# A change to a kernel

A Trainium2 kernel in Tile for eight cores. Each change is traced through the code before it is run; then its result is given, and at the end why.

## The inputs

From the reference program:

~~~python
D_MODEL = 1024
BATCH = 1
SEQ = 1024
DEPTH = 1
GRID_W = 64
CTX_LEN = 256
EPS = 1e-6
GLA_HEADS = 4
GLA_DK = 64
GLA_DV = 128
GLA_QK = GLA_HEADS * GLA_DK
GLA_V = GLA_HEADS * GLA_DV
GLA_RANK = 16
GLA_TAU = 16.0
GLA_CHUNK = 64
FNET_GROUPS = 4
FNET_GD = 64
FNET_W = FNET_GROUPS * FNET_GD
RG_HEADS = 4
RG_HD = 64
RG_W = RG_HEADS * RG_HD
RG_C = 8.0
CONV_W = 4
CONV_LEFT = 1
MIX_W = GLA_V + FNET_W + RG_W
D_FF = -(-8 * D_MODEL // (3 * 256)) * 256
OFF_K = GLA_QK
OFF_V = OFF_K + GLA_QK
OFF_DEC = OFF_V + GLA_V
OFF_OG = OFF_DEC + 2 * GLA_RANK
OFF_F = OFF_OG + GLA_V
OFF_RX = OFF_F + FNET_W
OFF_RG = OFF_RX + RG_W
N_IN = OFF_RG + RG_W
IN_SPLITS = (OFF_K, OFF_V, OFF_DEC, OFF_OG, OFF_F, OFF_RX, OFF_RG)
kernel_name = 'hybrid_gla_fnet_rglru_prefix_dit'
_drawn_inputs = setup_float32
def setup_float32(seed: int = 0) -> dict:
    key = jax.random.key(0)
    ks = jax.random.split(key, 26)
    D = D_MODEL
    def nrm(k, shape, s):
        return jax.random.normal(k, shape, jnp.float32) * s
    u = jax.random.uniform(ks[19], (DEPTH, 2, RG_W), jnp.float32, 0.9, 0.999)
    p = u ** (1.0 / RG_C)
    rg_lam = jnp.log(p) - jnp.log1p(-p)
    return {
        'x': nrm(ks[0], (BATCH, SEQ, D), 1.0),
        'c': nrm(ks[1], (BATCH, D), 1.0),
        'ctx': nrm(ks[2], (BATCH, CTX_LEN, D), 1.0),
        'c_ctx': nrm(ks[3], (D,), 1.0),
        'w_ada': nrm(ks[4], (DEPTH, D, 6 * D), D ** -0.5),
        'b_ada': nrm(ks[5], (DEPTH, 6 * D), 0.01),
        'g_pre_mix': 1.0 + nrm(ks[6], (DEPTH, D), 0.05),
        'g_post_mix': 1.0 + nrm(ks[7], (DEPTH, D), 0.05),
        'g_pre_ffn': 1.0 + nrm(ks[8], (DEPTH, D), 0.05),
        'g_post_ffn': 1.0 + nrm(ks[9], (DEPTH, D), 0.05),
        'w_in': nrm(ks[10], (DEPTH, D, N_IN), D ** -0.5),
        'w_dec': nrm(ks[11], (DEPTH, 2, GLA_RANK, GLA_QK), GLA_RANK ** -0.5),
        'b_dec': nrm(ks[12], (DEPTH, 2, GLA_QK), 0.1),
        'g_gla': 1.0 + nrm(ks[13], (DEPTH, GLA_DV), 0.05),
        'w_conv': nrm(ks[14], (DEPTH, CONV_W, RG_W), CONV_W ** -0.5),
        'b_conv': nrm(ks[15], (DEPTH, RG_W), 0.01),
        'w_rg_a': nrm(ks[16], (DEPTH, 2, RG_HEADS, RG_HD, RG_HD), RG_HD ** -0.5),
        'b_rg_a': nrm(ks[17], (DEPTH, 2, RG_W), 0.01),
        'w_rg_x': nrm(ks[18], (DEPTH, 2, RG_HEADS, RG_HD, RG_HD), RG_HD ** -0.5),
        'b_rg_x': nrm(ks[20], (DEPTH, 2, RG_W), 0.01),
        'rg_lam': rg_lam,
        'w_out': nrm(ks[21], (DEPTH, MIX_W, D), MIX_W ** -0.5),
        'w_ffn_gate': nrm(ks[22], (DEPTH, D, D_FF), D ** -0.5),
        'w_ffn_up': nrm(ks[23], (DEPTH, D, D_FF), D ** -0.5),
        'w_ffn_down': nrm(ks[24], (DEPTH, D_FF, D), D_FF ** -0.5),
    }
def setup_float32(seed=0):
    import zlib
    import numpy as np
    out = dict(_drawn_inputs(seed))
    spreads = {}
    factors = {'ctx': 2.971,
     'b_ada': 2.997,
     'b_dec': 6.745,
     'g_gla': 8.0,
     'b_conv': 5.612,
     'b_rg_a': 64.0,
     'b_rg_x': 64.0}
    for name, (base, spread) in spreads.items():
        noise = np.random.default_rng([zlib.crc32(name.encode()), seed]).standard_normal(out[name].shape)
        drawn = base * np.exp(spread * noise) if base else spread * noise
        out[name] = jnp.asarray(drawn.astype(out[name].dtype))
    for name, factor in factors.items():
        out[name] = (out[name] * factor).astype(out[name].dtype)
    return out
def setup_inputs():
    return {k: jnp.asarray(v).astype(jnp.bfloat16) for k, v in setup_float32(0).items()}
~~~

## The kernel

This version passes the check below. Parts that the changes do not touch are left out, as marked.

~~~python
import numpy as np
import ml_dtypes
from concourse import mybir
import concourse.bass as bass
from concourse.libnrt import PhysicalAddress, get_dma_mask_from_physical, logical_to_physical_core_id
DBG = None
BF = mybir.dt.bfloat16
F32 = mybir.dt.float32
U8 = mybir.dt.uint8
AF = mybir.ActivationFunctionType
OP = mybir.AluOpType
AB = ("core_a", "core_b")
GRP = [list(range(8))]
EPS = 1e-6
C_UI, C_UO, C_WI, C_WO, C_ON, C_CS, C_I2, C_N = 0, 130, 260, 388, 516, 644, 772, 900
C_J, C_SQ, C_SK = 0, 128, 256
def input_shard_spec():
    return {
        "x": (None, "hbm", None),
        "w_dec": (None, None, None, AB),
        "b_dec": (None, None, AB),
        "w_conv": (None, None, AB),
# ... lines 23 to 29 left out
def const_tables():
# ... lines 31 to 34 left out
    lo, hi = (t <= 63) * 1.0, (t >= 64) * 1.0
# ... lines 36 to 50 left out
    for half in range(2):
        hm[half, :, 0:128] = np.eye(128)[::-1] if half else np.eye(128)
        for o in range(5):
            j = o - 1 if half == 0 else 3 - o
            if 0 <= j < 4:
                hm[half, j, 128 + o] = 1
# ... lines 57 to 64 left out
    for r in range(8):
        half, h = r & 1, r >> 1
        tok = 128 * (7 - h if half else h) + np.arange(128)[None, :]
        for hf in range(2):
            for tt in range(4):
                s = 128 * tt + p
                s = 1023 - s if hf else s
                ang = 2 * np.pi * ((s * tok) % 1024) / 1024
                d[r, :, hf * 8 + tt * 2] = np.cos(ang) / 32
                d[r, :, hf * 8 + tt * 2 + 1] = -np.sin(ang) / 32
    bf = ml_dtypes.bfloat16
    return a.astype(bf), hm.astype(bf), b.astype(bf), d.reshape(8, 128, 2048).astype(bf)
class Mem:
    def __init__(self, pool, size):
        self.pool, self.size, self.live = pool, size, []
    def __call__(self, name, shape, dtype, s0, s1, at=None):
        n = int(np.prod(shape[1:])) * {BF: 2, F32: 4, U8: 1}[dtype]
        n = (n + 63) // 64 * 64
        off = 0
        for o, m, a, b in sorted(self.live):
            if a <= s1 and s0 <= b and off < o + m and o < off + n:
                off = o + m
        if at is not None:
            off = at
        assert off + n <= self.size, (name, off, n)
        self.live.append((off, n, s0, s1))
        return self.pool.tile(shape, dtype, name=name, tag=name, offset=off)
def kernel(tc, ins, outs):
    nc = tc.nc
    out = outs[0]
    NB0 = 5
    V, S, G, PE, SP = nc.vector, nc.scalar, nc.gpsimd, nc.tensor, nc.sync
    def act(o, i, f, scale=1.0, bias=0.0, **kw):
        S.activation(o, i, f, bias=bias, scale=scale, **kw)
    def dbg(name, ap):
        if DBG is not None:
            DBG(nc, name, ap)
    with tc.sbuf_pool(name="sb", bufs=1) as pool, tc.psum_pool(name="pp", bufs=8) as pp:
        T = Mem(pool, 192 * 1024 - 2048)
        def ps(shape, dtype=F32, name="ps"):
            return pp.tile(shape, dtype, name=name, tag="ps")
        def nosync(a, b):
            tc.add_manual_dep(a.ins, b.ins.name, mybir.DependencyInfo(mybir.DependencyClass.NoSync, mybir.DependencyReason.DATA), reason="order")
        def sync(a, b):
            tc.add_manual_dep(a.ins, b.ins.name, mybir.DependencyInfo(mybir.DependencyClass.Sync, mybir.DependencyReason.DATA), reason="paced")
        rA = T("rA", [16, 128], BF, 0, 1)
        rB = T("rB", [2, 128], BF, 0, 1)
        rC = T("rC", [8, 128], BF, 0, 1)
        rows2 = T("rows2", [29, 128], BF, 0, 4.5)
        wgu = [[T(f"w{j}{b}", [128, 8, 256], BF, 0, 7) for b in range(NB0)] for j in "gu"]
        wo = [T(f"wo{k}", [128, 1024], BF, 0, 6) for k in range(8)]
        idt = T("idt", [128, 128], BF, 0, 9)
        ct = T("ct", [128, C_N], BF, 0, 9)
        ctd = T("ctd", [128, 134], BF, 0, 1)
        ct2 = T("ct2", [128, 384], BF, 0, 4.5)
        dt_ = T("dt", [128, 16, 128], BF, 0, 6)
        cst = T("cst", [128, 5], F32, 0, 9)
        ones1 = T("ones1", [1, 128], BF, 0, 9)
        wa1 = T("wa1", [128, 8, 256], BF, 0, 1)
        xt = [T(f"xt{t}", [128, 1024], BF, 0, 1 + (t < 2)) for t in range(6)]
        wi = T("wi", [128, 8, 608], BF, 0, 3.2)
        wa2 = T("wa2", [128, 8, 512], BF, 0, 4)
        xo = T("xo", [128, 1024], BF, 0, 6)
        dn = T("dn", [97, 2, 64], BF, 0, 1)
        dw = T("dw", [97, 2, 64], BF, 0, 4.5)
        rgn = T("rgn", [64, 2, 2, 64], BF, 0, 1)
        rgw = T("rgw", [64, 2, 2, 64], BF, 0, 4.5)
        bn = T("bn", [1, 3, 2, 64], BF, 0, 1)
        bw = T("bw", [1, 3, 2, 64], BF, 0, 4.5)
        wcn = T("wcn", [5, 64], BF, 0, 1)
        mm1 = T("mm1", [128, 2, 2], F32, 0, 1)
        ev1 = T("ev1", [128, 8, 4], F32, 0, 4.5)
        lr = T("lr", [97, 768], BF, 0, 3.2)
        cnp, hnp, bnp, dnp = const_tables()
        idr = nc.inline_tensor(np.eye(128).astype(ml_dtypes.bfloat16), name="itab")
        cdr = nc.inline_tensor(cnp, name="ctab")
        hdr = nc.inline_tensor(hnp, name="htab")
        bdr = nc.inline_tensor(bnp, name="btab")
        ddr = nc.inline_tensor(dnp, name="dtab")
        S.dma_start(out=idt[:], in_=idr[:, :])
        S.preload_act_table_set("natural_log_exp_and_others")
        psp = SP.partition_id()
        pgp = G.partition_id()
        pdv = V.partition_id()
        S.dma_start(out=rA[0:8, :], in_=ins["c"][0, :].rearrange("(a p) -> a p", p=128))
        S.dma_start(out=rA[8:16, :], in_=ins["c_ctx"][:].rearrange("(a p) -> a p", p=128))
        S.dma_start(out=rC[:], in_=ins["g_pre_mix"][0, :].rearrange("(a p) -> a p", p=128))
        S.dma_start(out=ct[:], in_=cdr[:, :])
        S.dma_start(out=wcn[0:4, :], in_=ins["w_conv"][0, :, :])
        S.dma_start(out=wcn[4:5, :], in_=ins["b_conv"][:, :])
        hsp = psp % 2
        hsq = psp // 2
        paced = []
        def load_slow(o, i, depth=3, behind=None):
            d = SP.dma_start(out=o, in_=i)
            if behind is not None:
                sync(d, behind)
            if len(paced) >= depth:
                sync(d, paced[-depth])
            paced.append(d)
        def load_x(t):
            SP.dma_start(out=xt[2 + t][:], in_=ins["x"][0, bass.ds((hsp * (3 - 2 * t) + t) * 128, 128), :])
        def load_c(t, behind=None):
            load_slow(xt[t][:], ins["ctx"][0, bass.ds((hsp * (1 - 2 * t) + t) * 128, 128), :], behind=behind)
        def load_w(o, n, base, st):
            src = ins["w_in"][0, :, base:base + n] if st == 0 else ins["w_in"][0, :, bass.ds(hsq * st + base, n)]
            load_slow(wi[:, :, o:o + n], src.rearrange("(k p) f -> p k f", p=128))
        ffn_loads = []
        def add_ffn(b):
            for j, n in enumerate(("w_ffn_gate", "w_ffn_up")):
                for q in range(2):
                    ffn_loads.append((wgu[j][b][:, 4 * q:4 * q + 4, :],
                                      ins[n][0, 512 * q:512 * q + 512, 256 * b:256 * b + 256].rearrange("(k p) f -> p k f", p=128)))
        def emit(n, behind=None, depth=3):
            for o, i in ffn_loads[:n]:
                load_slow(o, i, depth, behind)
                behind = None
            del ffn_loads[:n]
        SP.dma_start(out=rB[:], in_=ins["b_ada"][0, bass.ds(psp * 256, 256)].rearrange("(a p) -> a p", p=128))
        SP.dma_start(out=wa1[:], in_=ins["w_ada"][0, :, bass.ds(psp * 256, 256)].rearrange("(k p) f -> p k f", p=128))
        load_x(0)
        SP.dma_start(out=ctd[:], in_=hdr[bass.ds(hsp, 1), :, :].rearrange("a p f -> p (a f)"))
        load_x(1)
        load_x(2)
        load_x(3)
        cm = tc.collective(replica_groups=GRP, shared_outs=[ev1[:]], sems=1)
        cc = cm.__enter__()
        V.memset(cst[:, 0:1], 1.0)
        V.memset(cst[:, 1:2], EPS)
        V.memset(cst[:, 2:3], 1.0 + 2.0 ** -22)
        V.memset(cst[:, 3:4], float(np.log(0.5)))
        G.memset(dn[64:97, :, :], 0.0)
        V.memset(ones1[:], 1.0)
        one_c, eps_c, tiny_c, lnh_c = cst[:, 0:1], cst[:, 1:2], cst[:, 2:3], cst[:, 3:4]
        G.dma_start(out=dn[64:80, 0, :], in_=ins["w_dec"][0, 0, :, :])
        G.dma_start(out=dn[80:96, 1, :], in_=ins["w_dec"][0, 1, :, :])
        G.dma_start(out=dn[96:97, :, :], in_=ins["b_dec"][:, :, :])
        G.dma_start(out=rgn[:, 0, :, :], in_=ins["w_rg_a"][0, :, 0, :, :].rearrange("d i o -> i d o"))
        G.dma_start(out=rgn[:, 1, :, :], in_=ins["w_rg_x"][0, :, 0, :, :].rearrange("d i o -> i d o"))
        S.dma_start(out=bn[:, 0, :, :], in_=ins["b_rg_a"][:, :, :])
        S.dma_start(out=bn[:, 1, :, :], in_=ins["b_rg_x"][:, :, :])
        S.dma_start(out=bn[:, 2, :, :], in_=ins["rg_lam"][:, :, :])
        V.memset(lr[96:97, :], 1.0)
        pm, idn = ctd[:, 0:128], idt[:]
        ET = mybir.EngineType
        with tc.manual_schedule(engines={ET.PE, ET.Activation, ET.DVE, ET.Pool}):
            rx = T("rx", [64, 8, 68], BF, 0, 3.2)
            rxc = T("rxc", [64, 260], BF, 0, 3.2)
            am = T("am", [128, 2, 4, 128], BF, 2, 4.5)
            V.memset(rx[:], 0.0)
            V.memset(rxc[:], 0.0)
            hgp = pgp % 2
            G.tensor_copy(cst[:, 4:5], cst[:, bass.ds(hgp, 1)])
            def warm(n):
                p = ps([128, 512])
                for _ in range(n):
                    PE.matmul(p[:], idn, ct[:, 0:512], start=True, stop=True, skip_group_check=True)
            prA = ps([128, 16], BF)
            PE.transpose(prA[:], rA[:], idn[0:16, 0:16])
            prm1 = T("prm1", [128, 10], F32, 0, 4.5)
            sgm = T("sgm", [128, 16], F32, 0, 1)
            scb = T("scb", [128, 2, 8], BF, 0, 4)
            tp = T("tp", [128, 6], F32, 0, 4.5)
            hT = T("hT", [128, 8, 768], BF, 1, 3.2)
            junk = T("junk", [128, 1024], BF, 1, 1)
            junk2 = T("junk2", [128, 1024], BF, 1, 1)
            dg = T("dg", [64, 5, 128], BF, 1, 3.2)
            sst = [T(f"ss{t}", [128, 2, 2], F32, 1, 1) for t in range(6)]
            sst[4] = sst[3]
            def square_a(t, c=0):
                act(junk[:], xt[t][:], AF.Square, accum_out=sst[t][:, 0, c:c + 1])
            def square_v(t, c=0):
                V.scalar_tensor_tensor(junk2[:], xt[t][:], 1.0, xt[t][:], OP.mult, OP.mult, accum_out=sst[t][:, 0, c:c + 1])
            def scales(t, n=1):
                ss = sst[t]
                act(ss[:, 1, 0:n], ss[:, 0, 0:n], AF.Ln, scale=1.0 / 1024, bias=eps_c)
                act(ss[:, 1, 0:n], ss[:, 1, 0:n], AF.Exp, scale=-0.5)
            def apply(t, c=0, E=V):
                E.tensor_scalar(xt[t][:], xt[t][:], sst[t][:, 1, c:c + 1], None, OP.mult)
            pxs = []
            def xposes(t):
                for k2 in range(4):
                    for q in range(2):
                        PE.transpose(pxs[k2][:, q, t * 128:t * 128 + 128], xt[2 + t][:, (2 * k2 + q) * 128:(2 * k2 + q) * 128 + 128], pm)
            V.tensor_scalar(sgm[:], prA[:], -1.0, 40.0, OP.mult, OP.min)
            act(sgm[:], sgm[:], AF.Exp)
            V.tensor_scalar(sgm[:], sgm[:], 1.0, None, OP.add)
            V.reciprocal(sgm[:], sgm[:])
            V.tensor_tensor(scb[:].rearrange("p a b -> p (a b)"), sgm[:], prA[:], OP.mult)
            warm(4)
            prB = ps([128, 10], BF)
            PE.transpose(prB[:, 0:2], rB[:], idn[0:2, 0:2])
            PE.transpose(prB[:, 2:10], rC[:], idn[0:8, 0:8])
            V.tensor_copy(prm1[:], prB[:])
            pm1 = ps([128, 2, 2])
            for b in range(2):
                for k in range(8):
                    PE.matmul(pm1[:, b, :], wa1[:, k, b * 128:b * 128 + 128], scb[:, :, k], start=(k == 0), stop=(k == 7),
                              skip_group_check=True)
            gate1 = V.tensor_tensor(mm1[:], pm1[:], prm1[:, 0:2].unsqueeze(2).to_broadcast([128, 2, 2]), OP.add)
            inc1 = cc.remote_dma_broadcast_einops(ev1[:], mm1[:].rearrange("p a b -> p (a b)"), remote_sem=cc.sems[0], repeat="R p f -> S p R f")
            load_c(0, behind=gate1)
            load_w(384, 64, 1824, 64)
            load_w(448, 32, 1024, 0)
            load_c(1)
            load_w(64, 64, 256, 64)
            load_w(128, 128, 512, 128)
            load_w(480, 64, 2080, 64)
            load_w(544, 64, 1568, 64)
            load_slow(ct2[:], bdr[:, :])
            load_w(0, 64, 0, 64)
            load_w(256, 128, 1056, 128)
            SP.dma_start(out=rows2[0:8, :], in_=ins["g_pre_ffn"][0, :].rearrange("(a p) -> a p", p=128))
            SP.dma_start(out=rows2[8:9, :], in_=ins["g_gla"][:, :])
            SP.dma_start(out=rows2[9:13, :], in_=ins["b_ada"][0, bass.ds(psp * 512 + 2048, 512)].rearrange("(a p) -> a p", p=128))
            SP.dma_start(out=rows2[13:21, :], in_=ins["g_post_mix"][0, :].rearrange("(a p) -> a p", p=128))
            SP.dma_start(out=rows2[21:29, :], in_=ins["g_post_ffn"][0, :].rearrange("(a p) -> a p", p=128))
            for q in range(2):
                load_slow(wa2[:, 4 * q:4 * q + 4, :],
                          ins["w_ada"][0, 512 * q:512 * q + 512, bass.ds(psp * 512 + 2048, 512)].rearrange("(k p) f -> p k f", p=128))
            for q in range(2):
                load_slow(dt_[:, 8 * q:8 * q + 8, :].rearrange("p a b -> p (a b)"),
                          ddr[bass.ds(psp, 1), :, 1024 * q:1024 * q + 1024].rearrange("a p f -> p (a f)"))
            osp = (hsq * (hsp * 2 + 1) + hsp * 3) % 4
            load_slow(xo[:], ins["x"][0, bass.ds(osp * 128, 128), :])
            for k in (4, 5, 0, 1, 2, 3, 6, 7):
                load_slow(wo[k][:], ins["w_out"][0, 128 * k:128 * k + 128, :])
# ... lines 292 to 316 left out
            for o in range(5):
                G.tensor_scalar(dg[:, o, :], ct[0:64, C_I2:C_I2 + 128], tp[0:64, o:o + 1], None, OP.mult)
            cc.wait_inc(cc.sems[0], inc1, acquire=[ev1[:]])
            cm.__exit__(None, None, None)
            mod1 = ev1[:].rearrange("p r (b c) -> p (r b) c", c=2)
# ... lines 322 to 332 left out
            def evac(on_act, k, px, lo, c):
                if on_act:
                    act(hT[:, k, lo[0]:lo[1]], px, AF.Identity, scale=g1[:, k, c:c + 1], bias=mod1[:, k, c:c + 1])
                else:
                    V.tensor_scalar(hT[:, k, lo[0]:lo[1]], px, g1[:, k, c:c + 1], mod1[:, k, c:c + 1], OP.mult, OP.add)
            pcs = {}
            def cposes(k2):
                pcs[k2] = ps([128, 2, 256], BF)
                for q in range(2):
                    for t in range(2):
                        PE.transpose(pcs[k2][:, q, t * 128:t * 128 + 128], xt[t][:, (2 * k2 + q) * 128:(2 * k2 + q) * 128 + 128], pm)
            def cevac(k2, on_act):
                for q in range(2):
                    evac(on_act, 2 * k2 + q, pcs[k2][:, q, :], (0, 256), 1)
            def proj(o, m, lo, n, p=None, ks=range(8)):
                p = ps([128, n]) if p is None else p
                for k in ks:
                    PE.matmul(p[0:m, :], wi[:, k, o:o + m], hT[:, k, lo:lo + n], start=(k == 0), stop=(k == 7))
                return p
            def proj_kv(p, t, ks=range(8)):
                for k in ks:
                    PE.matmul(p[:, t % 2, :], hT[:, k, t * 128:t * 128 + 128], wi[:, k, 64:256], start=(k == 0), stop=(k == 7),
                              skip_group_check=True)
            for k2 in range(4):
                for q in range(2):
                    evac(k2 % 2, 2 * k2 + q, pxs[k2][:, q, :], (256, 768), 0)
            pb = ps([128, 3])
            for j in range(3):
                PE.matmul(pb[:, j:j + 1], bw[:, j, :, :].rearrange("p a b -> p (a b)"), ones1[:, 0:1], start=True, stop=True,
                          skip_group_check=True)
            rc = T("rc", [128, 3], F32, 1, 4.5)
            kk = T("kk", [128, 4], F32, 1, 4.5)
            kv = T("kv", [128, 6, 192], BF, 2, 4.5)
            rgf = T("rgf", [128, 512], BF, 2, 4.5)
            u = T("u", [128, 768], BF, 2, 3.2)
            th = T("th", [128, 2, 768], F32, 2, 3.2)
            aa = T("aa", [128, 768], F32, 2, 4.5)
            a2 = T("a2", [128, 768], F32, 2, 3.2)
            bx = T("bx", [128, 768], F32, 2, 4.5)
            hi = T("hi", [64, 768], F32, 2, 4.5)
            ho = T("ho", [64, 512], F32, 3, 4.5)
            msg = T("msg", [64, 129], F32, 3, 4.5)
            y0 = T("y0", [128, 640], F32, 3, 3.2)
            sp = T("sp", [128, 640], BF, 3, 4.5)
            po = proj(384, 96, 256, 512)
            scales(0)
            apply(0, 0, G)
            act(rx[:, :, 2:66], po[0:64, :].rearrange("p (a b) -> p a b", b=64), AF.Copy)
            V.tensor_copy(rc[:], pb[:])
            V.tensor_scalar(kk[:, 2:3], rc[:, 2:3], -1.0, None, OP.mult)
            V.tensor_scalar(kk[:, 0:1], kk[:, 2:3], 40.0, None, OP.min)
            square_v(1)
            scales(1)
            act(kk[:, 0:1], kk[:, 0:1], AF.Exp)
            act(kk[:, 0:1], kk[:, 0:1], AF.Ln, bias=one_c)
            S.preload_act_table_set("exp_and_others")
            V.tensor_copy(lr[64:96, 256:768], po[64:96, :])
            apply(1)
            pu, puc = ps([128, 512]), ps([128, 256])
            for o in range(5):
                PE.matmul(pu[:], dg[:, o, :], rx[0:64, :, o:o + 64], start=(o == 0), stop=(o == 4))
            pl = ps([128, 4, 128])
            plc = ps([128, 2, 64])
            plf, plcf = pl[:].rearrange("p a b -> p (a b)"), plc[:].rearrange("p a b -> p (a b)")
            for t in range(2, 6):
                PE.matmul(pl[:, t - 2, :], lr[64:97, t * 128:t * 128 + 128], dw[64:97, :, :].rearrange("p a b -> p (a b)"),
                          start=True, stop=True, skip_group_check=True)
            cposes(0)
            cposes(1)
            V.tensor_tensor(kk[:, 0:1], kk[:, 0:1], kk[:, 2:3], OP.max)
            V.tensor_scalar(kk[:, 2:3], kk[:, 0:1], -4.0, None, OP.mult)
            V.tensor_scalar(rc[:, 0:2], rc[:, 0:2], 0.5, None, OP.mult)
            V.tensor_scalar(u[:, 256:768], pu[:], tp[:, 5:6], None, OP.add)
            cevac(0, True)
            cevac(1, False)
            def gates(lo, n):
                for j in range(2):
                    p = ps([128, n])
                    PE.matmul(p[:], rgw[:, j, :, :].rearrange("p a b -> p (a b)"), u[0:64, lo:lo + n], start=True, stop=True)
                    act(th[:, j, lo:lo + n], p[:], AF.Tanh, scale=0.5, bias=rc[:, j:j + 1])
            def decays(lo, n):
                act(aa[:, lo:lo + n], th[:, 0, lo:lo + n], AF.Exp, scale=kk[:, 2:3], bias=kk[:, 2:3])
            gates(256, 512)
            cposes(2)
# ... lines 417 to 442 left out
            V.tensor_tensor(a2[:, 0:256], aa[:, 0:256], aa[:, 0:256], OP.mult)
            V.scalar_tensor_tensor(th[:, 1, 0:256], th[:, 1, 0:256], 1.0, u[:, 0:256], OP.add, OP.mult)
            p01, p45 = ps([128, 2, 192]), ps([128, 2, 192])
            proj_kv(p01, 0)
            proj_kv(p01, 1)
            proj_kv(p45, 4)
            proj_kv(p45, 5)
            V.tensor_copy(kv[:, 0:2, :], p01[:])
            V.tensor_copy(kv[:, 4:6, :], p45[:])
            pp2 = proj(480, 128, 256, 512, None, range(3))
            act(y0[:], y0[:], AF.Ln, bias=one_c)
            act(a2[:], a2[:], AF.Ln, scale=-1.0, bias=tiny_c)
            V.tensor_tensor(sp[:, 128:640], y0[:, 128:640], plf, OP.max)
            V.tensor_tensor(sp[:, 0:128], y0[:, 0:128], plcf, OP.max)
            spc = sp[:, 0:128].rearrange("p (a b) -> p a b", b=64)
            spo = sp[:, 128:640].rearrange("p (a d b) -> p a d b", d=2, b=64)
            act(a2[:, 0:256], a2[:, 0:256], AF.Exp, scale=0.5, bias=lnh_c)
            act(a2[:, 256:768], a2[:, 256:768], AF.Exp, scale=0.5, bias=lnh_c)
            V.tensor_tensor(bx[:, 0:256], a2[:, 0:256], th[:, 1, 0:256], OP.mult)
            G.tensor_tensor(bx[:, 256:768], a2[:, 256:768], th[:, 1, 256:768], OP.mult)
            def mm(o, l, r, start=True, stop=True):
                PE.matmul(o, l, r, start=start, stop=stop, skip_group_check=True)
            WI, WO, J = ct[:, C_WI:C_WI + 128], ct[:, C_WO:C_WO + 128], ct2[:, C_J:C_J + 128]
            pwf = ps([128, 6, 64])
            mm(pwf[:, 0:2, :], WI, spc, True, False)
            mm(pwf[:, 2:6, :], WI, spo[:, :, 0, :], True, False)
            mm(pwf[:, 0, :], J, spc[:, 1, :], False, False)
            for t in range(4):
                mm(pwf[:, 0:2 + t, :], J, spo[:, t, 0:1, :].to_broadcast([128, 2 + t, 64]), False, t == 3)
            pw = ps([128, 8, 64])
            mm(pw[:, 0:2, :], WI, spc, True, False)
            mm(pw[:, 2:5, :], WI, spo[:, 0:3, 0, :])
            mm(pw[:, 5:8, :], WO, spo[:, 1:4, 1, :])
            mm(pw[:, 0, :], J, spc[:, 1, :], False, True)
            proj(480, 128, 256, 512, pp2, range(3, 8))
            e3f = T("e3f", [128, 6, 64], BF, 3, 4.5)
            e3 = T("e3", [128, 8, 64], BF, 3, 4.5)
            kef = T("kef", [128, 6, 64], BF, 3, 4.5)
            ke = T("ke", [128, 8, 64], BF, 3, 4.5)
            e1 = T("e1", [128, 512], BF, 3, 4.5)
            e2 = T("e2", [128, 512], BF, 3, 4.5)
            exd = T("exd", [128, 8], F32, 3, 4.5)
            cd = T("cd", [128, 4], F32, 3, 4.5)
            ge = T("ge", [64, 512], F32, 3, 4.5)
            fc = T("fc", [128, 512], BF, 3, 4.5)
            qk = T("qk", [128, 512], BF, 3, 4.5)
            act(e3f[:], pwf[:], AF.Exp)
            V.tensor_tensor_scan(hi[:, 0:256], aa[0:64, 0:256], bx[0:64, 0:256], 0.0, OP.mult, OP.add)
            V.tensor_tensor(kef[:], e3f[:], kv[:, :, 0:64], OP.mult)
            pS = ps([64, 128])
            for i in range(6):
                mm(pS[:], kef[:, i, :], kv[:, i, 64:192], i == 0, i == 5)
            act(e3[:], pw[:], AF.Exp)
            act(msg[:, 0:128], pS[:], AF.Copy)
            V.tensor_tensor_scan(hi[:, 256:768], aa[0:64, 256:768], bx[0:64, 256:768], hi[:, 255:256], OP.mult, OP.add)
            V.tensor_copy(msg[:, 128:129], hi[:, 767:768])
            ym = T("ym", [128, 4, 2, 256], BF, 2, 5)
            evf = T("evf", [128, 8, 512], BF, 3, 5)
            ev2 = T("ev2", [128, 8, 4], F32, 2, 7)
            evs = T("evs", [64, 8, 129], F32, 3, 4.5)
            evy = T("evy", [128, 8, 256], BF, 3.4, 5)
            G.memset(ym[64:128, :, :, 128:256], 0.0)
            scS = T("scS", [128, 4, 128], BF, 3, 4.5)
            G.memset(scS[64:128, 3, :], 0.0)
            cm = tc.collective(replica_groups=GRP, shared_outs=[evf[:], ev2[:], evs[:], evy[:]], sems=4)
            cc = cm.__enter__()
            incs = cc.remote_dma_broadcast_einops(evs[:], msg[:], remote_sem=cc.sems[2], repeat="R p f -> S p R f")
            V.tensor_copy(rgf[:], pp2[:])
            rg = rgf[0:64, :]
            G.tensor_tensor(ge[:], rg, rg, OP.mult)
            G.tensor_scalar(ge[:], ge[:], 0.044715, 1.0, OP.mult, OP.add)
            G.tensor_tensor(ge[:], ge[:], rg, OP.mult)
            pex = ps([128, 12])
            for s in range(1, 4):
                mm(pex[0:64, s:s + 1], spo[:, s - 1, 0, :], ct[:, C_UI + 129:C_UI + 130])
                mm(pex[64:128, s:s + 1], spo[:, 3 - s, 1, :], ct[:, C_UO + 129:C_UO + 130])
            for s in range(4):
                mm(pex[0:64, 4 + s:5 + s], spo[:, s, 0, :], ct[:, C_UI + 128:C_UI + 129])
                mm(pex[64:128, 4 + s:5 + s], spo[:, max(2 - s, 0), 1, :], ct[:, C_UO + 128:C_UO + 129])
            for t in range(4):
                mm(pex[64:128, 8 + t:9 + t], spo[:, t, 1, :], ct[:, C_UO + 128:C_UO + 129], True, t == 3)
                for t2 in range(t + 1, 4):
                    mm(pex[64:128, 8 + t:9 + t], spo[:, t2, 1, :], ct[:, C_UO + 129:C_UO + 130], False, t2 == 3)
            act(exd[:, 1:8], pex[:, 1:8], AF.Exp)
            act(cd[64:128, :], pex[64:128, 8:12], AF.Exp)
            V.tensor_tensor(ke[:, 0:5, :], e3[:, 0:5, :], kv[:, 0:5, 0:64], OP.mult)
            V.tensor_tensor(ke[:, 5:8, :], e3[:, 5:8, :], kv[:, 3:6, 0:64], OP.mult)
# ... lines 530 to 567 left out
            G.tensor_tensor(qd[64:128, :].rearrange("p (a b) -> p a b", b=128), qt[64:128, :].rearrange("p (a b) -> p a b", b=128),
                            cd[64:128, :].unsqueeze(2).to_broadcast([64, 4, 128]), OP.mult)
            cc.wait_inc(cc.sems[2], incs, acquire=[evs[:]])
            pg = proj(256, 128, 256, 512)
            lg = T("lg", [128, 512], F32, 3, 4.5)
# ... lines 573 to 615 left out
            V.tensor_scalar(ggh[:], prm[:, 8:9], 0.5, None, OP.mult)
            cc.wait_inc(cc.sems[0], incf, acquire=[evf[:]])
            inc2 = cc.remote_dma_broadcast_einops(ev2[:], mm2[:], remote_sem=cc.sems[1], repeat="R p f -> S p R f")
            sq = T("sq", [128, 512], BF, 4, 4.5)
            act(sq[:], potf, AF.Square)
            pss = ps([128, 512])
            PE.matmul(pss[:], ct[:, C_ON:C_ON + 128], sq[:], start=True, stop=True)
            ln = T("ln", [128, 512], F32, 4, 4.5)
            rn = T("rn", [128, 512], BF, 4, 4.5)
            yg = T("yg", [128, 512], BF, 4, 4.5)
            act(ln[:], pss[:], AF.Ln, bias=eps_c)
            act(rn[:], ln[:], AF.Exp, scale=-0.5)
            V.tensor_tensor(ho[:], ho[:], hi[:, 256:768], OP.add)
            V.scalar_tensor_tensor(ym[0:64, :, 0, 128:256], ho[:].rearrange("p (a b) -> p a b", b=128), 0.5,
                                   tg[:].rearrange("p (a b) -> p a b", b=128), OP.mult, OP.mult)
            V.scalar_tensor_tensor(yg[:], potf, ggh[:], og[:], OP.mult, OP.mult)
            V.tensor_copy(ym[0:64, :, 1, 255:127:-1], ym[0:64, :, 0, 128:256])
            for c in range(2):
                V.tensor_tensor(ym[:, :, c, 0:128] if c == 0 else ym[:, :, c, 127::-1], yg[:].rearrange("p (a b) -> p a b", b=128),
                                rn[:].rearrange("p (a b) -> p a b", b=128), OP.mult)
            dbg("ym", ym[:, :, 0, :])
            incy = cc.remote_dma_broadcast_einops(evy[:], ym[:].rearrange("p a c f -> p (a c) f"), remote_sem=cc.sems[3],
                                                  rearrange="R p S f -> S p R f")
            yF = T("yF", [128, 2, 128], BF, 3.6, 6)
            gp = T("gp", [128, 2, 1024], BF, 3.6, 9)
            gd = T("gd", [128, 2, 8, 128], BF, 3.6, 5)
            gc = T("gc", [128, 2, 8], F32, 3.6, 5)
            m2 = T("m2", [128, 8], F32, 3.6, 7)
            sx = T("sx", [128, 24], F32, 4, 6)
            jx = T("jx", [128, 1024], BF, 4, 5)
            evf5 = evf[:].rearrange("p (b h c) (t f) -> p b h c t f", b=2, h=2, t=4)
            for b in range(2):
                py = ps([128, 128])
                for hh in range(2):
                    n = 0
                    for hf in range(2):
                        for tt in range(4):
                            for cs in range(2):
                                PE.matmul(py[64 * hh:64 * hh + 64, :], evf5[:, b, hh, hf, tt, cs * 64:cs * 64 + 64],
                                          dt_[:, hf * 8 + tt * 2 + cs, :], start=(n == 0), stop=(n == 15), skip_group_check=True)
                                n += 1
                V.tensor_copy(yF[:, b, :], py[:])
            cc.wait_inc(cc.sems[1], inc2, acquire=[ev2[:]])
            e2v = ev2[:].rearrange("p r b -> p (r b)")
            for j in range(2):
                V.tensor_tensor(gc[:, j, :], e2v[:, 24 * j:24 * j + 8], prm[:, 13 + 8 * j:21 + 8 * j], OP.mult)
            V.scalar_tensor_tensor(m2[:], e2v[:, 16:24], 1.0, prm[:, 0:8], OP.add, OP.mult)
            act(jx[:], xo[:], AF.Square, accum_out=sx[:, 0:1])
            for j in range(2):
                E = (V, G)[j]
                E.tensor_tensor(gd[:, j, :, :], idn.unsqueeze(1).to_broadcast([128, 8, 128]),
                                gc[:, j, :].unsqueeze(2).to_broadcast([128, 8, 128]), OP.mult)
            def rows_of(j):
                for n in range(2):
                    p = ps([128, 512])
                    PE.matmul(p[:], ct[:, C_ON:C_ON + 128], gd[:, j, 4 * n:4 * n + 4, :], start=True, stop=True)
                    act(gp[:, j, n * 512:n * 512 + 512], p[:], AF.Copy, scale=128.0)
# ... lines 673 to 678 left out
            warm(6)
            cc.wait_inc(cc.sems[3], incy, acquire=[evy[:]])
            cm.__exit__(None, None, None)
            yT = T("yT", [128, 4, 128], BF, 5, 6)
# ... lines 683 to 715 left out
            for n in range(2):
                c = slice(n * 512, n * 512 + 512)
                V.scalar_tensor_tensor(x1[:, c], tz[:, c], r1, xo[:, c], OP.mult, OP.add)
                if n == 0:
                    act(xb[:, c], x1[:, c], AF.Copy, scale=r2)
                else:
                    V.tensor_scalar(xb[:, c], x1[:, c], r2, None, OP.mult)
            dbg("x1", x1[:])
            for q in range(4):
                pt = ps([128, 2, 128], BF)
                for k in range(2):
                    PE.transpose(pt[:, k, :], xb[:, (2 * q + k) * 128:(2 * q + k) * 128 + 128], idn)
                for k in range(2):
                    kk_ = 2 * q + k
                    if q % 2 == 0:
                        act(hf2[:, kk_, :], pt[:, k, :], AF.Identity, scale=m2[:, kk_:kk_ + 1], bias=e2v[:, 8 + kk_:9 + kk_])
                    else:
                        V.tensor_scalar(hf2[:, kk_, :], pt[:, k, :], m2[:, kk_:kk_ + 1], e2v[:, 8 + kk_:9 + kk_], OP.mult, OP.add)
            dbg("hf2", hf2[:])
            S.preload_act_table_set("silu_and_others")
            for b in range(NB0 + 3, 11):
                for j in range(2):
                    wgu[j].append(T(f"w{'gu'[j]}{b}", [128, 8, 256], BF, 4.6, 7))
                add_ffn(b)
            emit(99, depth=6)
            wd = [T(f"wd{k}", [128, 1024], BF, 4.6 if k < 13 else 6.1, 8) for k in range(22)]
            for k in range(22):
                load_slow(wd[k][:], ins["w_ffn_down"][0, 128 * k:128 * k + 128, :], 6)
            at = T("at", [128, 22, 128], BF, 7, 8)
            sl = [T(f"sl{i}", [128, 2, 128], F32, 7, 7) for i in range(3)]
            for b in range(11):
                pgu = ps([128, 2, 2, 128])
                for s in range(2):
                    for j in range(2):
                        for k in range(8):
                            PE.matmul(pgu[:, j, s, :], wgu[j][b][:, k, s * 128:s * 128 + 128], hf2[:, k, :], start=(k == 0), stop=(k == 7),
                                      skip_group_check=True)
                if b == 2:
                    rows_of(1)
                act(sl[b % 3][:], pgu[:, 0, :, :], AF.Silu)
                V.tensor_tensor(at[:, 2 * b:2 * b + 2, :], sl[b % 3][:], pgu[:, 1, :, :], OP.mult)
            S.preload_act_table_set("natural_log_exp_and_others")
            zt = T("zt", [128, 1024], F32, 8, 9)
            sy = T("sy", [128, 8], F32, 8, 9)
            jy = T("jy", [128, 512], BF, 8, 8)
            parts = ((0, 512), (512, 896), (896, 1024))
            pd = [ps([128, hi_ - lo]) for lo, hi_ in parts]
            KL = 17
# ... lines 764 to 780 left out
            NP = 4
            W = 1024 // NP
# ... lines 783 to 816 left out
~~~

## The check

Each version is built for the chip and then run in the instruction-level simulator with its race detector on. The run must end, and the outputs must be finite and agree with the reference within bounds. A version can fail by a data race, a semaphore race, a deadlock, NaN or inf, wrong values, a read of memory that it has not written, or a refusal by the build. The simulator fills memory that was never written with NaN and refuses most reads of bytes that still belong to an earlier tile. Tile gives a tile its slot at its first write; tiles of one tag take their slots in the order in which the code first writes them, while other ready work may be reordered; a deadlock over slots is found when the kernel is built.

## Change 1, to the kernel above

~~~diff
--- before.py
+++ after.py
@@ -74,21 +74,37 @@
                 d[r, :, hf * 8 + tt * 2 + 1] = -np.sin(ang) / 32
     bf = ml_dtypes.bfloat16
     return a.astype(bf), hm.astype(bf), b.astype(bf), d.reshape(8, 128, 2048).astype(bf)
+OFFS = {
+    "rA": 97408, "rB": 97664, "rC": 97920, "rows2": 178112, "wg0": 48704, "wg1": 52800, "wg2": 56896, "wg3": 60992, "wg4": 65088,
+    "wu0": 69184, "wu1": 73280, "wu2": 77376, "wu3": 81472, "wu4": 85568, "wo0": 126528, "wo1": 128576, "wo2": 130624,
+    "wo3": 132672, "wo4": 134720, "wo5": 136768, "wo6": 138816, "wo7": 140864, "idt": 182144, "ct": 179776, "ctd": 97088,
+    "ct2": 125760, "dt": 89664, "cst": 183040, "ones1": 182400, "wa1": 30208, "xt0": 34304, "xt1": 36352, "xt2": 38400,
+    "xt3": 40448, "xt4": 42496, "xt5": 44544, "wi": 12288, "wa2": 22016, "xo": 142912, "dn": 98176, "dw": 178368, "rgn": 96576,
+    "rgw": 177600, "bn": 95808, "bw": 174720, "wcn": 98432, "mm1": 48640, "ev1": 178880, "lr": 107584, "rx": 161344,
+    "rxc": 109120, "am": 121664, "prm1": 179008, "sgm": 98560, "scb": 179072, "tp": 179136, "hT": 0, "junk": 46592,
+    "junk2": 93760, "dg": 158784, "ss0": 98624, "ss1": 98688, "ss2": 98752, "ss3": 98816, "ss4": 98880, "ss5": 98944,
+    "g1": 179200, "rc": 179264, "kk": 179328, "kv": 119360, "rgf": 162432, "u": 157248, "th": 38400, "aa": 110144, "a2": 101952,
+    "bx": 113216, "hi": 116288, "ho": 123712, "msg": 177024, "y0": 105024, "sp": 160064, "e3f": 175488, "e3": 163456,
+    "kef": 176256, "ke": 164480, "e1": 165504, "e2": 166528, "exd": 179392, "cd": 179456, "ge": 144960, "fc": 167552,
+    "qk": 168576, "ym": 93760, "evf": 30208, "ev2": 182656, "evs": 44544, "evy": 97856, "scS": 169600, "st": 147008, "tg": 149056,
+    "qt": 170624, "kt": 171648, "qd": 172672, "lg": 151104, "og": 153152, "prm": 182784, "mm2": 183104, "ggh": 179520,
+    "pas": 155200, "wg5": 5632, "wu5": 9728, "wg6": 13824, "wu6": 17920, "wg7": 38400, "wu7": 101952, "rs": 159296, "rb": 178624,
+    "sq": 4096, "ln": 42496, "rn": 161344, "yg": 173696, "yF": 5120, "gp": 106048, "gd": 0, "gc": 183168, "m2": 183232,
+    "sx": 182912, "jx": 157248, "yT": 4096, "yR": 181632, "tz": 0, "jn": 30208, "x1": 22016, "xb": 33280, "hf2": 35328,
+    "wg8": 26112, "wu8": 42496, "wg9": 110144, "wu9": 114240, "wg10": 118336, "wu10": 122432, "wd0": 46592, "wd1": 144960,
+    "wd2": 147008, "wd3": 149056, "wd4": 151104, "wd5": 153152, "wd6": 155200, "wd7": 159296, "wd8": 161344, "wd9": 163392,
+    "wd10": 165440, "wd11": 167488, "wd12": 169536, "wd13": 171584, "wd14": 173632, "wd15": 175680, "wd16": 177728, "wd17": 30208,
+    "wd18": 89664, "wd19": 91712, "wd20": 93760, "wd21": 95808, "at": 0, "sl0": 32256, "sl1": 37376, "sl2": 97856, "zt": 5632,
+    "sy": 35328, "jy": 32256, "ob0": 33280, "ob1": 33792, "ob2": 34304, "ob3": 34816, "gat0": 9728, "gat1": 13824, "gat2": 17920,
+    "gat3": 26112,
+}
 class Mem:
     def __init__(self, pool, size):
-        self.pool, self.size, self.live = pool, size, []
-    def __call__(self, name, shape, dtype, s0, s1, at=None):
+        self.pool, self.size = pool, size
+    def __call__(self, name, shape, dtype, s0, s1):
         n = int(np.prod(shape[1:])) * {BF: 2, F32: 4, U8: 1}[dtype]
-        n = (n + 63) // 64 * 64
-        off = 0
-        for o, m, a, b in sorted(self.live):
-            if a <= s1 and s0 <= b and off < o + m and o < off + n:
-                off = o + m
-        if at is not None:
-            off = at
-        assert off + n <= self.size, (name, off, n)
-        self.live.append((off, n, s0, s1))
-        return self.pool.tile(shape, dtype, name=name, tag=name, offset=off)
+        assert OFFS[name] + n <= self.size, name
+        return self.pool.tile(shape, dtype, name=name, tag=name, offset=OFFS[name])
 def kernel(tc, ins, outs):
     nc = tc.nc
     out = outs[0]
@@ -149,9 +165,6 @@
         S.dma_start(out=rA[0:8, :], in_=ins["c"][0, :].rearrange("(a p) -> a p", p=128))
         S.dma_start(out=rA[8:16, :], in_=ins["c_ctx"][:].rearrange("(a p) -> a p", p=128))
         S.dma_start(out=rC[:], in_=ins["g_pre_mix"][0, :].rearrange("(a p) -> a p", p=128))
-        S.dma_start(out=ct[:], in_=cdr[:, :])
-        S.dma_start(out=wcn[0:4, :], in_=ins["w_conv"][0, :, :])
-        S.dma_start(out=wcn[4:5, :], in_=ins["b_conv"][:, :])
         hsp = psp % 2
         hsq = psp // 2
         paced = []
@@ -187,6 +200,7 @@
         load_x(1)
         load_x(2)
         load_x(3)
+        SP.dma_start(out=ct[:], in_=cdr[:, :])
         cm = tc.collective(replica_groups=GRP, shared_outs=[ev1[:]], sems=1)
         cc = cm.__enter__()
         V.memset(cst[:, 0:1], 1.0)
@@ -196,14 +210,13 @@
         G.memset(dn[64:97, :, :], 0.0)
         V.memset(ones1[:], 1.0)
         one_c, eps_c, tiny_c, lnh_c = cst[:, 0:1], cst[:, 1:2], cst[:, 2:3], cst[:, 3:4]
+        G.dma_start(out=wcn[0:4, :], in_=ins["w_conv"][0, :, :])
+        G.dma_start(out=wcn[4:5, :], in_=ins["b_conv"][:, :])
         G.dma_start(out=dn[64:80, 0, :], in_=ins["w_dec"][0, 0, :, :])
         G.dma_start(out=dn[80:96, 1, :], in_=ins["w_dec"][0, 1, :, :])
         G.dma_start(out=dn[96:97, :, :], in_=ins["b_dec"][:, :, :])
         G.dma_start(out=rgn[:, 0, :, :], in_=ins["w_rg_a"][0, :, 0, :, :].rearrange("d i o -> i d o"))
         G.dma_start(out=rgn[:, 1, :, :], in_=ins["w_rg_x"][0, :, 0, :, :].rearrange("d i o -> i d o"))
-        S.dma_start(out=bn[:, 0, :, :], in_=ins["b_rg_a"][:, :, :])
-        S.dma_start(out=bn[:, 1, :, :], in_=ins["b_rg_x"][:, :, :])
-        S.dma_start(out=bn[:, 2, :, :], in_=ins["rg_lam"][:, :, :])
         V.memset(lr[96:97, :], 1.0)
         pm, idn = ctd[:, 0:128], idt[:]
         ET = mybir.EngineType
@@ -216,9 +229,9 @@
             hgp = pgp % 2
             G.tensor_copy(cst[:, 4:5], cst[:, bass.ds(hgp, 1)])
             def warm(n):
-                p = ps([128, 512])
-                for _ in range(n):
-                    PE.matmul(p[:], idn, ct[:, 0:512], start=True, stop=True, skip_group_check=True)
+                p = ps([128, 128])
+                for _ in range(4 * n):
+                    PE.matmul(p[:], idn, idn, start=True, stop=True, skip_group_check=True)
             prA = ps([128, 16], BF)
             PE.transpose(prA[:], rA[:], idn[0:16, 0:16])
             prm1 = T("prm1", [128, 10], F32, 0, 4.5)
@@ -263,6 +276,9 @@
                               skip_group_check=True)
             gate1 = V.tensor_tensor(mm1[:], pm1[:], prm1[:, 0:2].unsqueeze(2).to_broadcast([128, 2, 2]), OP.add)
             inc1 = cc.remote_dma_broadcast_einops(ev1[:], mm1[:].rearrange("p a b -> p (a b)"), remote_sem=cc.sems[0], repeat="R p f -> S p R f")
+            G.dma_start(out=bn[:, 0, :, :], in_=ins["b_rg_a"][:, :, :])
+            G.dma_start(out=bn[:, 1, :, :], in_=ins["b_rg_x"][:, :, :])
+            G.dma_start(out=bn[:, 2, :, :], in_=ins["rg_lam"][:, :, :])
             load_c(0, behind=gate1)
             load_w(384, 64, 1824, 64)
             load_w(448, 32, 1024, 0)
@@ -376,7 +392,6 @@
             sp = T("sp", [128, 640], BF, 3, 4.5)
             po = proj(384, 96, 256, 512)
             scales(0)
-            apply(0, 0, G)
             act(rx[:, :, 2:66], po[0:64, :].rearrange("p (a b) -> p a b", b=64), AF.Copy)
             V.tensor_copy(rc[:], pb[:])
             V.tensor_scalar(kk[:, 2:3], rc[:, 2:3], -1.0, None, OP.mult)
@@ -387,6 +402,7 @@
             act(kk[:, 0:1], kk[:, 0:1], AF.Ln, bias=one_c)
             S.preload_act_table_set("exp_and_others")
             V.tensor_copy(lr[64:96, 256:768], po[64:96, :])
+            apply(0)
             apply(1)
             pu, puc = ps([128, 512]), ps([128, 256])
             for o in range(5):
@@ -465,14 +481,14 @@
             WI, WO, J = ct[:, C_WI:C_WI + 128], ct[:, C_WO:C_WO + 128], ct2[:, C_J:C_J + 128]
             pwf = ps([128, 6, 64])
             mm(pwf[:, 0:2, :], WI, spc, True, False)
-            mm(pwf[:, 2:6, :], WI, spo[:, :, 0, :], True, False)
+            mm(pwf[:, 2:6, :], WI, spo[:, :, 0, :], False, False)
             mm(pwf[:, 0, :], J, spc[:, 1, :], False, False)
             for t in range(4):
                 mm(pwf[:, 0:2 + t, :], J, spo[:, t, 0:1, :].to_broadcast([128, 2 + t, 64]), False, t == 3)
             pw = ps([128, 8, 64])
             mm(pw[:, 0:2, :], WI, spc, True, False)
-            mm(pw[:, 2:5, :], WI, spo[:, 0:3, 0, :])
-            mm(pw[:, 5:8, :], WO, spo[:, 1:4, 1, :])
+            mm(pw[:, 2:5, :], WI, spo[:, 0:3, 0, :], False, False)
+            mm(pw[:, 5:8, :], WO, spo[:, 1:4, 1, :], False, False)
             mm(pw[:, 0, :], J, spc[:, 1, :], False, True)
             proj(480, 128, 256, 512, pp2, range(3, 8))
             e3f = T("e3f", [128, 6, 64], BF, 3, 4.5)
@@ -500,7 +516,7 @@
             evf = T("evf", [128, 8, 512], BF, 3, 5)
             ev2 = T("ev2", [128, 8, 4], F32, 2, 7)
             evs = T("evs", [64, 8, 129], F32, 3, 4.5)
-            evy = T("evy", [128, 8, 256], BF, 3.4, 5)
+            evy = T("evy", [128, 8, 256], BF, 3, 5)
             G.memset(ym[64:128, :, :, 128:256], 0.0)
             scS = T("scS", [128, 4, 128], BF, 3, 4.5)
             G.memset(scS[64:128, 3, :], 0.0)
@@ -738,7 +754,7 @@
                     wgu[j].append(T(f"w{'gu'[j]}{b}", [128, 8, 256], BF, 4.6, 7))
                 add_ffn(b)
             emit(99, depth=6)
-            wd = [T(f"wd{k}", [128, 1024], BF, 4.6 if k < 13 else 6.1, 8) for k in range(22)]
+            wd = [T(f"wd{k}", [128, 1024], BF, 4.6 if k < 17 else 6.1, 8) for k in range(22)]
             for k in range(22):
                 load_slow(wd[k][:], ins["w_ffn_down"][0, 128 * k:128 * k + 128, :], 6)
             at = T("at", [128, 22, 128], BF, 7, 8)
~~~

### Trace

1. The diff, in order.
 - `OFFS` and `Mem`: first fit by lifetimes becomes a fixed byte offset per name; `s0, s1` are now ignored.
 - `ct`, `wcn` and `bn` loads move: `ct` to SP after `load_x(3)`, `wcn` to G, `bn` to G after the first broadcast.
 - `warm`: a [128,128] PSUM tile, `idn` times `idn`, 4n matmuls.
 - `apply(0, 0, G)` becomes `apply(0)` on V, beside `apply(1)`.
 - `pwf` and `pw`: the later groups lose `start=True`.
 - `evy` and `wd` lifetime arguments change; they only reach ignored parameters.

2. Early loads. `ct` is still loaded under its own name before `dg` reads `ct[0:64, C_I2:...]`. `warm` now reads only `idt`, loaded first on ACT's queue. Its tile is 512 bytes in one bank, written whole with start each time. The DMAs from G are plain SBUF loads, legal there, and Tile makes the semaphores. `bn` follows a broadcast, but depends on nothing later. These places close.

3. `apply(0)` on V. `scales(0)` writes `sst[0][:, 1, 0:1]` on ACT before; `cposes(0)` reads `xt[0]` after. All operands are in SBUF. `xt0` is 34304 to 36352 and `evf` (30208 to 38400) is entered much later. Closed.

4. PSUM flags. `pwf` is 6·64·4 = 1536 bytes and `pw` is 8·64·4 = 2048 bytes: one bank each. Does `False` leave an accumulation onto old data? `mm(pw[:, 0:2, :], WI, spc, True, False)` covers 128 rows; the Trainium skill's PSUM page states that such a matmul clears the written-bits of the whole 2 KiB bank on the quadrants it writes. So columns 2:5 and 5:8 overwrite at first touch, and the bits of 0:2 survive for the `J` matmul to add. In `pwf` the same holds for 2:6. The change makes the sums sound.

5. The table, first for tiles live together. The main chain: `hT` 0+12288, `wi` 12288+9728 = 22016, `wa2` +8192 = 30208, `wa1` +4096 = 34304, six `xt` to 46592, `junk` to 48640, `mm1` to 48704, ten gate/up tiles of 4096 to 89664, `dt` to 93760. Above: `a2` 101952+3072 = 105024, `y0` +2560 = 107584, `lr` +1536 = 109120, `rxc` +576 = 109696 under `aa` 110144, then `bx`, `hi`, `kv`, `am`, `ho`, `ct2`, `wo0..7`, `xo` to 144960. `ct` is 179776+1856 = 181632. The highest end is `m2` near 183296, below 194560. Space closes.

6. Reuse for the collective. `evs` 44544+4160 = 48704 replaces `xt5`, `junk`, `mm1`. `ym` 93760 to 97856 replaces `junk2`, `bn`, `rgn`, `ctd`, `rA` and part of `rB`. `evy` 97856 to 101952 replaces small tiles of the opening. All of those have last printed uses before the collective opens (`pm` in `cposes` is the latest). Closed, as far as printed lines show.

7. Late weights. `wd13` to `wd16` run 171584 to 179776, over the end of `qt`, `kt`, `qd`, `yg`, `bw`, `e3f`, `kef`, `msg`, `rgw`, `rows2`, `dw`, `rb` and small tiles. No printed use of these follows the x1 stage. `wd16` ends exactly at `ct`. No collision found; some owners are in omitted lines.

8. `gd`: `T("gd", [128, 2, 8, 128], BF, 3.6, 5)` has 2·8·128·2 = 4096 bytes at offset 0, so 0 to 4096. When is it last read? `rows_of(j)` has `PE.matmul(p[:], ..., gd[:, j, 4 * n:4 * n + 4, :], ...)`, and the FFN loop has `if b == 2: rows_of(1)`. The declared end of 5 is therefore earlier than the real last read.

9. Who else takes bytes from 0? `at` (5632 bytes) and `tz`. For `at`: its b = 0 write on V must wait for `rows_of(1)` on PE. PE issues `pgu` for b = 0, 1, 2 and then two `p` tiles; five banks of the eight suffice if earlier tiles have drained. ACT does Silu 0 and Silu 1 into `sl0`, `sl1`, then the copies. So `at` alone would only be late, not stuck.

10. `tz`: its declaration is omitted, but its offset is 0 and `V.scalar_tensor_tensor(x1[:, c], tz[:, c], r1, xo[:, c], ...)` reads columns 0 to 1023. That is at least 2048 bytes per partition in `BF` or `F32`, inside `gd` either way. Its writer must precede this read, and that writer's slot is not free until `gd` has had all its readers.

11. Following the cycle: first write of `tz` waits for the release of `gd`; that release waits for `rows_of(1)`; PE is in `manual_schedule`, so `rows_of(1)` stays behind the `pgu` matmuls of b = 0 to 2; these read `hf2[:, k, :]`; `hf2` comes from transposes of `xb`; `xb` from `x1`; `x1` from `tz`. The chain returns to its start. With PE's order fixed by `manual_schedule`, no DMA time within it can open it.

12. Could the version before have met the same? There the offset came from first fit among all live tiles, which depends on omitted declarations, so where `gd` and `tz` fell cannot be formed. A short `gd` lifetime permitted an overlap without requiring one; the table now fixes it at byte 0 for both.

13. Forecast. The other hunks close, the PSUM hunk by the bank-wide clear. The fault that stands is the shared offset 0 of `gd` and `tz`, with `gd` read again at b = 2. It does not depend on the schedule: the slot wait is circular, and the build should report a deadlock before any value is computed. The remaining doubt lies in the omitted lines around `tz`.

Verdict before the run: it deadlocks (chance of passing: 10 in 100).

### Result

The version deadlocked.

~~~text
concourse.bass_interp.DeadlockException: Deadlock detected!
Tile gat0_1627 (needed by I-1636, InstRemoteDMABroadcastHostgenTriggerAnt from kernel.py::804) is waiting for a slot of tag 'gat0' (without tag= or offset=, a tile's tag is its name) of pool 'sb' (bufs=1); live tiles on the bytes of that tag's free slots: wu5_778.
Tile gat1_1628 (needed by I-1636, InstRemoteDMABroadcastHostgenTriggerAnt from kernel.py::804) is waiting for a slot of tag 'gat1' (without tag= or offset=, a tile's tag is its name) of pool 'sb' (bufs=1); live tiles on the bytes of that tag's free slots: wg6_779.
Tile gat2_1629 (needed by I-1636, InstRemoteDMABroadcastHostgenTriggerAnt from kernel.py::804) is waiting for a slot of tag 'gat2' (without tag= or offset=, a tile's tag is its name) of pool 'sb' (bufs=1); live tiles on the bytes of that tag's free slots: wu6_780.
Tile gat3_1630 (needed by I-1636, InstRemoteDMABroadcastHostgenTriggerAnt from kernel.py::804) is waiting for a slot of tag 'gat3' (without tag= or offset=, a tile's tag is its name) of pool 'sb' (bufs=1); live tiles on the bytes of that tag's free slots: wg8_1083.
Tile tz_1003 (needed by I-1012, InstTensorTensor from kernel.py::713) is waiting for a slot of tag 'tz' (without tag= or offset=, a tile's tag is its name) of pool 'sb' (bufs=1); live tiles on the bytes of that tag's free slots: gd_874.
If tiles on the same bytes must be live at the same time, give one of them other bytes, for example with offset= or a larger ring window.
Core 0, ins I-1013, InstActivation from kernel.py::114 deadlocked waiting for instruction I-1012, InstTensorTensor from kernel.py::713 to complete in instruction I-1013
Core 0, ins I-1014, InstActivation from kernel.py::114 deadlocked waiting for instruction I-1012, InstTensorTensor from kernel.py::713 to complete in instruction I-1014
Core 0, ins I-1014, InstActivation from kernel.py::114 deadlocked waiting for instruction I-1013, InstActivation from kernel.py::114 to start in instruction I-1014
[cut]
~~~

## Trying a fix

Steps 8 to 11 of the trace found this: `tz_1003` waits for `gd_874`, both at offset 0, and `rows_of(1)` still reads `gd`. The four `gat` tiles wait on FFN weights downstream. A repair needs 4096 bytes held through b = 2; all named ends stop at 183296.

~~~diff
--- before.py
+++ after.py
@@ -90,5 +90,5 @@
     "qt": 170624, "kt": 171648, "qd": 172672, "lg": 151104, "og": 153152, "prm": 182784, "mm2": 183104, "ggh": 179520,
     "pas": 155200, "wg5": 5632, "wu5": 9728, "wg6": 13824, "wu6": 17920, "wg7": 38400, "wu7": 101952, "rs": 159296, "rb": 178624,
-    "sq": 4096, "ln": 42496, "rn": 161344, "yg": 173696, "yF": 5120, "gp": 106048, "gd": 0, "gc": 183168, "m2": 183232,
+    "sq": 4096, "ln": 42496, "rn": 161344, "yg": 173696, "yF": 5120, "gp": 106048, "gd": 183296, "gc": 183168, "m2": 183232,
     "sx": 182912, "jx": 157248, "yT": 4096, "yR": 181632, "tz": 0, "jn": 30208, "x1": 22016, "xb": 33280, "hf2": 35328,
     "wg8": 26112, "wu8": 42496, "wg9": 110144, "wu9": 114240, "wg10": 118336, "wu10": 122432, "wd0": 46592, "wd1": 144960,
~~~

`gd` then runs from 183296 to 187392, after `m2` and below the limit 194560, and no other table entry reaches those bytes. `tz` and `at` no longer wait for `rows_of(1)`, so the cycle is gone. The risk is a second reuse fault behind this one, among tiles whose shapes or last reads are left out, such as `jn`, `rs` or `pas`. The printed neighbours fit, so that weighs little. Chance of passing: 88 in 100.

The patched version passed the check.

The run confirms that moving `gd` alone to 183296 removes the cycle and that no second fault stood behind it; the patched version was not run on a chip. The patch cures the fault and adds no order. It gives up only the reuse of byte 0 for `gd`, so the highest end rises from 183296 to 187392, still below 194560; the fixed table stays. By the printed code, moving `tz` to free bytes, clear of `gd`, would also open the cycle, with `at` still waiting for `rows_of(1)` as in step 9; that was not run.

## Why change 1 failed

The rule comes from Tile and the message: tiles on the same bytes cannot be live together, and a slot is taken at first write. A tile with one slot (`bufs=1`) on those bytes whose first write must come before the last read of the earlier tile, through data or through the order of an engine, can therefore never get its slot. Here `rows_of(1)` reads nothing that comes from `tz`; it only stands on PE behind the `pgu` matmuls, which do.

The version before has the same chain and passed, so first fit had put the two tiles on different bytes; which bytes rests on omitted lines. Changing only the declared end of `gd` would be inert, because `Mem` no longer reads `s0, s1`.

On a chip. The build stops while the instructions are being ordered, so no program exists and nothing reaches a chip.

The trace in hindsight. The forecast was right, and steps 8 to 11 decided it. The sizes recount: `gd` 4096 bytes, `at` 5632, `evs` 8·129·4 = 4128 (4160 rounded up to 64), and the main chain ending at 144960. The list in step 9 is short: `hT` also has offset 0, but its last printed read, in `proj(256, 128, 256, 512)`, comes before `gd` is written, so it has no part in the cycle.

Step 10 rested on the omitted declaration of `tz` and on an omitted writer; the message settles both. The earlier offsets that step 12 could not form stay unknown, but since that version passed, they did not overlap. The patched version alters one offset and passed, so the hunks of steps 2 to 4 and the rest of the layout of steps 5 to 7 ran to their end together; none was tested alone.

To carry over. When an allocator that uses lifetimes is replaced by a fixed offset table, find each tile's real last read in engine order, not its declared end. Then check whether the first write of any tile on the same bytes must come before that read, through the data chain, through engine order or through both together.
